# A change to a kernel

A Trainium2 kernel in Tile for eight cores. Each change is traced through the code before it is run; then its result is given, and at the end why.

## The inputs

From the reference program:

~~~python
D_MODEL = 1024
BATCH = 1
SEQ = 256
DEPTH = 2
ATTN_HEADS = 8
ATTN_HEAD_DIM = 64
ATTN_WIDTH = ATTN_HEADS * ATTN_HEAD_DIM
POOL_WINDOWS = (2, 4, 8, 16)
POOL_GROUPS = len(POOL_WINDOWS)
POOL_GROUP_DIM = 64
POOL_WIDTH = POOL_GROUPS * POOL_GROUP_DIM
SSM_GROUPS = 16
SSM_GROUP_DIM = 16
SSM_STATE = 64
SSM_WIDTH = SSM_GROUPS * SSM_GROUP_DIM
MIX_WIDTH = ATTN_WIDTH + POOL_WIDTH + SSM_WIDTH
Q_BLOCK = 128
Q_OFF = 0
K_OFF = Q_OFF + ATTN_WIDTH
V_OFF = K_OFF + ATTN_WIDTH
F_OFF = V_OFF + ATTN_WIDTH
P_OFF = F_OFF + ATTN_HEADS
S_OFF = P_OFF + POOL_WIDTH
N_IN = S_OFF + SSM_WIDTH
FFN_DIM = 2816
N_EXPERTS = 8
TOP_K = 2
EXPERT_DIM = 3584
N_DENSE = (DEPTH + 1) // 2
N_MOE = DEPTH // 2
RMS_EPS = 1e-6
DT_MIN = 1e-3
DT_MAX = 1e-1
NEG_INF = -1e30
kernel_name = "hybrid_fox_pool_s5_moe_trunk"
~~~

The reference program's inputs, by name, type and shape, before any split over the cores:

~~~text
x: bfloat16 [1, 256, 1024]
norm_mix_pre: bfloat16 [2, 1024]
norm_mix_post: bfloat16 [2, 1024]
norm_ffn_pre: bfloat16 [2, 1024]
norm_ffn_post: bfloat16 [2, 1024]
w_in: bfloat16 [2, 1024, 2056]
b_forget: bfloat16 [2, 8]
pool_w: bfloat16 [2, 4, 64, 64]
pool_scale: bfloat16 [2, 256]
ssm_a_re: bfloat16 [2, 16, 64]
ssm_a_im: bfloat16 [2, 16, 64]
ssm_b_re: bfloat16 [2, 16, 64, 16]
ssm_b_im: bfloat16 [2, 16, 64, 16]
ssm_c_re: bfloat16 [2, 16, 16, 64]
ssm_c_im: bfloat16 [2, 16, 16, 64]
ssm_d: bfloat16 [2, 16, 16]
ssm_log_dt: bfloat16 [2, 16]
ssm_w_glu: bfloat16 [2, 256, 256]
ssm_b_glu: bfloat16 [2, 256]
branch_norm_attn: bfloat16 [2, 512]
branch_norm_pool: bfloat16 [2, 256]
branch_norm_ssm: bfloat16 [2, 256]
w_out: bfloat16 [2, 1024, 1024]
ffn_w_gate: bfloat16 [1, 1024, 2816]
ffn_w_up: bfloat16 [1, 1024, 2816]
ffn_w_down: bfloat16 [1, 2816, 1024]
moe_router: bfloat16 [1, 1024, 8]
moe_w_gate: bfloat16 [1, 8, 1024, 3584]
moe_w_up: bfloat16 [1, 8, 1024, 3584]
moe_w_down: bfloat16 [1, 8, 3584, 1024]
~~~

## The kernel

This version passes the check below. Parts that the changes do not touch are left out, as marked.

~~~python
from contextlib import ExitStack
import ml_dtypes
import numpy as np
import concourse.bass as bass
from concourse import mybir
from concourse.kernels.custom_comms.mesh import tile_mesh_alltoall_device
BF = mybir.dt.bfloat16
F16 = mybir.dt.float16
F32 = mybir.dt.float32
ACT = mybir.ActivationFunctionType
ALU = mybir.AluOpType
AX = mybir.AxisListType
GROUPS = [list(range(8))]
EIGHT = ("core_a", "core_b", "hbm")
PAIRS = ("core_a", "core_b")
EPS = 1e-6
MAGIC = 12582912.0
ET = mybir.EngineType
LNEXP = "natural_log_exp_and_others"
SYNC = mybir.DependencyInfo(mybir.DependencyClass.Sync, mybir.DependencyReason.DATA)
def input_shard_spec():
    return {
# ... lines 23 to 40 left out
def _const_bf16():
    p = np.arange(128)
    ident = np.eye(128)
    tri = (p[:, None] <= p[None, :]).astype(np.float64)
    mask = np.where(p[None, :] <= p[:, None], 0.0, -1e30)
    branch = np.where(p < 64, 0, np.where(p < 96, 1, 2))
    width = np.where(p < 64, 512.0, 256.0)
    bones = (branch[:, None] == branch[None, :]) / width[None, :]
    ones = np.ones((128, 128))
    return np.concatenate([ident, tri, ones, mask, bones, ones / 1024.0], axis=1).astype(ml_dtypes.bfloat16)
def _pool_tables():
    t = np.arange(256)
    out = []
    for w in (2, 4, 8, 16):
        cnt = np.minimum(t + 1.0, w)
        a = ((t[None, :] <= t[:, None]) & (t[None, :] > t[:, None] - w)) / cnt[:, None] - np.eye(256)
        at = a.T
        out.append(np.concatenate([at[:128, :], at[128:, 128:]], axis=1))
    return np.concatenate(out, axis=0).astype(np.float16)
def _core_tables():
    out = np.zeros((8, 128, 16), np.float32)
    for r in range(8):
        e = r // 2 * 2
        out[r, :, 0:e] = 1.0
        out[r, :, 8:8 + e + 1] = 1.0
    return out.reshape(8 * 128, 16)
def kernel(tc, ins, outs):
# ... lines 68 to 78 left out
    ):
        def psA():
            return pp.tile([128, 512], F32, tag="pa", bufs=4, name="pa")
        def psD():
            return pp.tile([128, 512], F32, tag="pd", bufs=4, name="pd")
        def four_banks(tag):
            return [pp.tile([128, 512], F32, tag=tag, bufs=4, name="bank") for _ in range(4)]
        def clear(t, eng):
            if eng is nc.vector:
                eng.memset(t[:], 0.0)
            else:
                eng.activation(out=t[:], in_=iota.unsqueeze(1).to_broadcast([128, 2, 256]), func=ACT.Copy, scale=0.0)
        class Carve:
            def __init__(self):
                self.t, self.off = ap.tile([128, 2944], F32, tag="S", name="scr"), 0
            def __call__(self, n, dtype):
                w = n if dtype == F32 else (n + 1) // 2
                w = (w + 7) // 8 * 8
                a = self.t[:, self.off:self.off + w]
                self.off += w
                assert self.off <= 2944, self.off
                return a if dtype == F32 else a.bitcast(dtype)
        in_flight, resume, wgu, wd, big = [], [], [], [], {}
        def bulk(dst, src):
            d = nc.sync.dma_start(out=dst, in_=src)
            if len(in_flight) >= 4:
                tc.add_manual_dep(d.ins, in_flight[-4].ins.name, SYNC, reason="few bulk loads in flight")
            if resume:
                tc.add_manual_dep(d.ins, resume.pop().ins.name, SYNC, reason="behind an exchange")
            in_flight.append(d)
        def win_pieces(w, l):
            src = ins["w_in"][l].rearrange("(k p) n -> p k n", p=128)
            yield w[:, :, 264:296], src[:, :, bass.ds(pid * 32 + 1800, 32)]
            yield w[:, :, 256:257], src[:, :, bass.ds(pid + 1536, 1)]
            for dst, off in ((128, pid * 64 + 1024), (192, (pid // 2) * 64 + 1544), (0, pid * 64), (64, pid * 64 + 512)):
                yield w[:, :, dst:dst + 64], src[:, :, bass.ds(off, 64)]
        def new_win():
            return wp.tile([128, 8, 512], BF, tag="win", name="win")
        def wout_pieces(l):
            w = big["wout"] = wp.tile([128, 8, 1024], BF, tag="wout", name="wout")
            src = ins["w_out"][l]
            for lo, hi, p0, p1 in ((0, 512, 0, 64), (512, 768, 64, 96), (768, 1024, 96, 128)):
                rows = src[lo:hi, :].rearrange("(r p) n -> p r n", p=p1 - p0)
                n = 128 // (p1 - p0)
                for h in range(0, 8, n):
                    yield w[p0:p1, h:h + n, :], rows[:, h:h + n, :]
        def ffn_pieces():
            ffn = wp.tile([128, 8704], BF, tag="ffnw", name="ffn")
# ... lines 127 to 137 left out
        def gu_pieces(c):
            pair = [wp.tile([128, 8, 512], BF, tag=f"{key}{c}", name=f"w{c}") for key in ("moe_w_gate", "moe_w_up")]
            wgu.append(pair)
            for w, key in zip(pair, ("moe_w_gate", "moe_w_up")):
                for e in range(2):
                    lo, hi = max(512 * c, 1792 * e), min(512 * (c + 1), 1792 * (e + 1))
                    if lo >= hi:
                        continue
                    src = ins[key][0, e].rearrange("(k p) n -> p k n", p=128)[:, :, lo - 1792 * e:hi - 1792 * e]
                    step = 2 if hi - lo == 512 else 4
                    for k in range(0, 8, step):
                        yield w[:, k:k + step, lo - 512 * c:hi - 512 * c], src[:, k:k + step, :]
        def wd_pieces():
            src = ins["moe_w_down"][0].rearrange("e (k p) n -> p (e k) n", p=128)
            for n, tag in ((8, "ffnw"), (8, "wout"), (8, "tab"), (4, "win")):
                w = wp.tile([128, n, 1024], BF, tag=tag, name="wd")
                wd.extend((w, k) for k in range(n))
            for h in range(2):
                for k in range(0, 28, 2):
                    w, i = wd[k]
                    yield w[:, i:i + 2, 512 * h:512 * (h + 1)], src[:, k:k + 2, 512 * h:512 * (h + 1)]
# ... lines 159 to 172 left out
        def pump(n, after=None):
            if after is not None:
                resume.append(nc.scalar.copy(out=tick[0:after.shape[0]], in_=after))
            for _ in range(n):
                piece = next(queue, None)
                if piece is not None:
                    bulk(*piece)
        tick = cp.tile([128, 1], F32, name="tick")
        TT = nc.vector.tensor_tensor
        PT = nc.gpsimd.tensor_tensor
        C0 = Carve()
        hall0 = ap.tile([128, 8, 256], F16, tag="h4", bufs=2, name="hall")
        first = ExitStack()
        def open_gather(hall):
            return tc.collective(replica_groups=GROUPS, shared_outs=[hall[:, 0:4, :], hall[:, 4:8, :]], sems=2)
# ... lines 188 to 190 left out
        cb = cp.tile([128, 768], BF, name="cb")
        nc.scalar.dma_start(out=cb[:, 0:128], in_=cb_d[:, 0:128])
        idh = cp.tile([128, 128], F16, name="idh")
        nc.vector.memset(idh[:], 0.0)
        prow = cp.tile([128, 128], BF, name="prow")
# ... lines 196 to 198 left out
        ci = cp.tile([128, 264], F32, name="ci")
# ... lines 200 to 205 left out
        tab = wp.tile([128, 4096], F32, tag="tab", name="tab")
        wglu = tab[:, 0:2048].bitcast(BF).rearrange("p (l r n) -> p l r n", l=2, r=8)
        tab_at = [2048]
        def intab(n, dtype):
            w = n if dtype == F32 else n // 2
            a = tab[:, tab_at[0]:tab_at[0] + w]
            tab_at[0] += (w + 7) // 8 * 8
            assert tab_at[0] <= 4096
            return a if dtype == F32 else a.bitcast(dtype)
        braw = intab(128, BF).rearrange("p (l n h) -> p l n h", l=2, n=2)
        craw = intab(512, BF)[0:32].rearrange("p (l n h) -> p l n h", l=2, n=2)
        nc.vector.memset(braw, 0.0)
        nc.vector.memset(craw, 0.0)
        sp = cp.tile([128, 2, 4], BF, name="sp")
        for g in range(2):
            nc.gpsimd.dma_start(out=sp[64 * g:64 * g + 64, :, 2:3], in_=ins["ssm_log_dt"][:, g:g + 1].partition_broadcast(64))
        for n, key in enumerate(("ssm_a_re", "ssm_a_im")):
            (nc.scalar if n else nc.gpsimd).dma_start(out=sp[:, :, n:n + 1], in_=ins[key].rearrange("l g (p o) -> (g p) l o", o=1))
        for n, sfx in enumerate(("re", "im")):
            for g in range(2):
# ... lines 226 to 234 left out
        core = cp.tile([128, 16], F32, name="core")
# ... lines 236 to 239 left out
        xT = ap.tile([128, 8, 32], F32, name="xT")
        for k in range(8):
            if k % 4 == 0:
                pt = pp.tile([128, 4, 32], BF, tag="pa", bufs=4, name="ptx")
# ... lines 244 to 246 left out
        epst = cp.tile([128, 1], F32, name="epst")
        nc.vector.memset(epst[:], EPS)
        par = cp.tile([128, 128], F32, name="par")
        def load_par(lo, hi):
            ptp = pp.tile([128, 128], BF, tag="pa", bufs=4, name="ptp")
            nc.tensor.transpose(ptp[:, 0:hi - lo], prow[lo:hi, :], identb[lo:hi, lo:hi])
            nc.vector.tensor_copy(out=par[:, lo:hi], in_=ptp[:, 0:hi - lo])
        def gvec(n, l):
            return par[:, n * 16 + l * 8:n * 16 + l * 8 + 8]
        nc.scalar.preload_act_table_set(LNEXP)
        load_par(0, 16)
        def stay_warm(n):
            t = psD()
            for _ in range(n):
                nc.tensor.matmul(t[:], identb, cb[:, 0:512], start=True, stop=True)
        def over_t(v):
            return v.unsqueeze(2).to_broadcast([v.shape[0], 8, 32])
        def over_k(v):
            return v.unsqueeze(1).to_broadcast([v.shape[0], 8, 32])
        HALF = (slice(0, 4), slice(4, 8))
        def half_k(v):
            return v.unsqueeze(1).to_broadcast([v.shape[0], 4, 32])
        def half_t(v):
            return v.unsqueeze(2).to_broadcast([v.shape[0], 4, 32])
        def new_sq():
            return ap.tile([128, 8, 32], BF, tag="sq", bufs=2, name="sq")
        def new_xg():
            return ap.tile([128, 8, 32], F32, tag="xg", bufs=1, name="xg")
        def mean_of(sq, lhsT, ss=None, h=(0, 1)):
            ss = psA() if ss is None else ss
            for k in range(4 * h[0], 4 * h[-1] + 4):
                nc.tensor.matmul(ss[:, 0:32], lhsT, sq[:, k, :], start=(k == 0), stop=(k == 7))
            return ss
        def scale_add(t, r, dst):
            for ks in HALF:
                TT(out=t[:, ks, :], in0=t[:, ks, :], in1=half_k(r[:]), op=ALU.mult)
            for ks in HALF:
                TT(out=dst[:, ks, :], in0=xT[:, ks, :], in1=t[:, ks, :], op=ALU.add)
        def rstd_of(ss):
            r = ap.tile([128, 32], F32, tag="rstd", bufs=2, name="rstd")
            nc.scalar.activation(out=r[:], in_=ss[:, 0:32], func=ACT.Ln, bias=epst[:, 0:1])
            nc.scalar.activation(out=r[:], in_=r[:], func=ACT.Exp, scale=-0.5)
            return r
        def prenorm_gather(n, l, n_pump):
            hall = ap.tile([128, 8, 256], F16, tag="h4", bufs=2, name="hall")
            with open_gather(hall) as cc:
                send_gather(cc, hall, n, l, n_pump)
            return hall[:]
        def send_gather(cc, hall, n, l, n_pump=0, warm=10):
# ... lines 296 to 303 left out
            h = ap.tile([128, 8, 32], F16, tag="hown", bufs=1, name="hown")
# ... lines 305 to 331 left out
        def small(out, in_):
            nc.sync.dma_start(out=out, in_=in_)
            pump(1)
        sd = cp.tile([128, 4], BF, name="sd")
# ... lines 336 to 339 left out
        pw = cp.tile([64, 2, 32], BF, name="pw")
# ... lines 341 to 353 left out
        router = cp.tile([128, 8, 10], BF, name="router")
        rrow = ap.tile([128, 2, 2, 256], BF, tag="sel", name="rrow")[0:8].rearrange("p a b c -> p (a b c)")
        small(out=rrow, in_=ins["moe_router"][0].rearrange("(k p) e -> k (p e)", p=128))
        pump(1)
        spf = cp.tile([128, 2, 4], F32, name="spf")
# ... lines 359 to 361 left out
        sv = cp.tile([128, 2, 16], F32, name="sv")
        def col(i, n=1):
            return sv[:, :, i:i + n]
        def ts(out, in0, a, b, op0, op1, eng=nc.vector):
            eng.tensor_scalar(out=out, in0=in0, scalar1=a, scalar2=b, op0=op0, op1=op1)
        are, aim = spf[:, :, 0:1], spf[:, :, 1:2]
# ... lines 368 to 375 left out
        ph1 = wp.tile([128, 2, 2, 256], F32, tag="moe_w_gate6", name="ph1")
# ... lines 377 to 414 left out
        def scaled_c():
            cr = sv[:, :, 8:9].to_broadcast([128, 2, 32])
            cim = sv[:, :, 9:10].to_broadcast([128, 2, 32])
            for n in range(2):
                PT(out=ctmp[:, :, n, :], in0=cc2[:, :, 1 - n, :], in1=cim, op=ALU.mult)
            for n in range(2):
                PT(out=cc2[:, :, n, :], in0=cc2[:, :, n, :], in1=cr, op=ALU.mult)
            PT(out=cT[:, :, 0, :], in0=cc2[:, :, 0, :], in1=ctmp[:, :, 0, :], op=ALU.subtract)
            PT(out=cc2[:, :, 1, :], in0=cc2[:, :, 1, :], in1=ctmp[:, :, 1, :], op=ALU.add)
            ts(cT[:, :, 2, :], cc2[:, :, 1, :], -1.0, 0.0, ALU.mult, ALU.add, nc.gpsimd)
            ts(cT[:, :, 1, :], cT[:, :, 0, :], -1.0, 0.0, ALU.mult, ALU.add, nc.gpsimd)
        bT = intab(512, BF)[0:32].rearrange("p (l n h) -> p l n h", l=2, n=2)
        cT = intab(192, F16).rearrange("p (l n h) -> p l n h", l=2, n=3)
        dd = cp.tile([32, 2, 32], BF, name="dd")
        sdf = cp.tile([128, 4], F32, name="sdf")
        nc.gpsimd.tensor_copy(out=idh[:], in_=identb)
        def params_rest():
            nc.gpsimd.tensor_copy(out=sdf[0:32, 0:2], in_=sd[0:32, 0:2])
            nc.gpsimd.tensor_copy(out=sdf[64:96, 2:4], in_=sd[64:96, 2:4])
            for l in range(2):
                ts(dd[:, l, :], identb[0:32, 0:32], sdf[0:32, l:l + 1], 0.0, ALU.mult, ALU.add, nc.gpsimd)
        def mixer(l, hT, win, n_pump):
            def tok(k, b):
                return hT[:, k, 128 * b:128 * (b + 1)]
            C = Carve()
            mine = ap.tile([128, 256], F16, tag="mine", name="mine")
            uT = C(256, F16)[0:32]
            p_u, p_tok, p_qk = psA(), psA(), psA()
            for ks in (range(4), range(4, 8)):
                for k in ks:
                    nc.tensor.matmul(p_u[0:32, 0:256], win[:, k, 264:296], hT[:, k, :], start=(k == 0), stop=(k == 7))
                if ks[0]:
                    (nc.scalar.copy if l else nc.vector.tensor_copy)(out=uT, in_=p_u[0:32, 0:256])
                if ks[0] and l == 0:
                    ptb = pp.tile([32, 4, 128], BF, tag="pa", bufs=4, name="ptb")
# ... lines 450 to 453 left out
                for b in range(2):
                    for k in ks:
                        nc.tensor.matmul(
                            p_tok[:, 256 * b:256 * b + 129], tok(k, b), win[:, k, 128:257], start=(k == 0 and b == 0), stop=(k == 7 and b == 1)
                        )
            p_bu = psD()
# ... lines 460 to 464 left out
            if l == 0:
                ptc = pp.tile([128, 4, 32], BF, tag="pd", bufs=4, name="ptc")
# ... lines 467 to 470 left out
            z = ap.tile([128, 2], F32, tag="z", name="z")
            za = ap.tile([128, 2], F32, tag="za", name="za")
# ... lines 473 to 483 left out
            def two(n):
                return cs[:, l, n, :].unsqueeze(1).to_broadcast([128, 2, 256])
# ... lines 486 to 496 left out
            zs = ap.tile([128, 2, 2], F32, tag="zs", name="zs")
            zh = ap.tile([128, 2], F16, tag="zh", name="zh")
# ... lines 499 to 531 left out
            st = ap.tile([128, 6], F32, tag="st", name="st")
            dg = C(256, F16).rearrange("p (b n) -> p b n", b=2)
            spans = ((0, 128), (128, 256))
            def rowmax(b):
                lo, n = spans[b]
                nc.vector.tensor_reduce(out=st[:, b:b + 1], in_=p_s[b][:, 0:n], axis=AX.X, op=ALU.max, negate=True)
            def soft(b):
                lo, n = spans[b]
                nc.scalar.activation(
                    out=pr[:, lo:lo + n], in_=p_s[b][:, 0:n], func=ACT.Exp, bias=st[:, b:b + 1], accum_out=st[:, 2 + b:3 + b]
                )
            def diag(b):
                nc.vector.reciprocal(out=st[:, 4 + b:5 + b], in_=st[:, 2 + b:3 + b])
                ts(dg[:, b, :], identb, st[:, 4 + b:5 + b], 0.0, ALU.mult, ALU.add, nc.gpsimd)
            def scan(n):
                nc.vector.tensor_tensor_scan(
                    out=zz[:, n, :], data0=sv[:, l, 3:4].to_broadcast([128, 256]), data1=t1[:, n, :], initial=0.0, op0=ALU.mult, op1=ALU.add
                )
# ... lines 550 to 580 left out
            mix = ap.tile([128, 8, 32], F16, tag="mix", name="mix")
# ... lines 582 to 592 left out
            mf = ap.tile([128, 8, 32], F32, tag="mf", name="mf")
# ... lines 594 to 597 left out
            for h, ks in enumerate(HALF):
                for ro in range(4 * h, 4 * h + 4):
                    for r in range(8):
                        nc.tensor.matmul(
                            pg[h][:, ro % 4, :], wglu[96:128, l, r, 32 * ro:32 * ro + 32], mix[96:128, r, :], start=False, stop=(r == 7 and ro % 4 == 3)
                        )
                nc.scalar.activation(out=gz[:, ks, :], in_=pg[h], func=ACT.Tanh, scale=0.5)
# ... lines 605 to 614 left out
            mn = ap.tile([128, 8, 32], F16, tag="mn", name="mn")
# ... lines 616 to 622 left out
            for h, ks in enumerate(HALF):
                po = p_x[h][:, 0:128].rearrange("p (m t) -> p m t", m=4)
                for rh in range(2):
                    for m in range(4):
                        for r_ in range(4 * rh, 4 * rh + 4):
                            nc.tensor.matmul(
                                po[:, m, :],
                                wout[:, r_, 128 * (4 * h + m):128 * (4 * h + m + 1)],
                                mn[:, r_, :],
                                start=(m == 0 and r_ == 0),
                                stop=(m == 3 and r_ == 7),
                            )
                nc.scalar.activation(out=sq[:, ks, :], in_=po, func=ACT.Square)
# ... lines 636 to 639 left out
        def new_part():
            part = ap.tile([128, 2, 8, 4, 32], F16, tag="h4", bufs=2, name="part")
            return [part[:, h] for h in range(2)]
        class Halves:
            def __init__(self, rec):
                self.rec = rec.rearrange("p (h r f) -> p h r f", h=2, r=8)
                self.stack, self.inc = ExitStack(), []
                self.cc = self.stack.enter_context(tc.collective(replica_groups=GROUPS, shared_outs=[self.half(0), self.half(1)], sems=2))
            def half(self, h):
                return self.rec[:, h].rearrange("p r f -> p (r f)")
            def send(self, part):
                h = len(self.inc)
                self.inc.append(
                    self.cc.remote_dma_broadcast_einops(
                        self.half(h), part.rearrange("p s m t -> p (s m t)"), remote_sem=self.cc.sems[h], rearrange="R p (S f) -> S p (R f)"
                    )
                )
            def sum_norm_add(self, n, l, warm, dst=None):
                dst = xT[:] if dst is None else dst
                g = gvec(n, l)
                t, sq, ss = new_xg(), new_sq(), psA()
                for h in range(2):
# ... lines 662 to 671 left out
                    mean_of(sq, ones1k, ss, (h,))
                    stay_warm(5 if h else warm)
                scale_add(t, rstd_of(ss), dst)
        params_rest()
        mixer(0, hT, win, 9)
        hT = prenorm_gather(2, 0, 11)
        ptr = pp.tile([128, 8, 8], BF, tag="pa", bufs=4, name="ptr")
# ... lines 679 to 685 left out
        S = Carve()
        hid = S(768, F16).rearrange("p (m t) -> p m t", m=3)
        halves = Halves(S(2048, F16))
        for m, w in enumerate((128, 128, 96)):
# ... lines 690 to 694 left out
            sg = ap.tile([128, 256], F32, tag="sg", bufs=2, name="sg")
            nc.scalar.activation(out=sg[0:w], in_=p_a[0:w, 0:256], func=ACT.Silu)
            nc.vector.tensor_tensor(out=hid[0:w, m, :], in0=sg[0:w], in1=p_b[0:w, 0:256], op=ALU.mult)
        nc.scalar.preload_act_table_set(LNEXP)
        part = new_part()
        for m in range(8):
            p_c = psD()
            for k, w in enumerate((128, 128, 96)):
                nc.tensor.matmul(p_c[:, 0:256], ffd[0:w, k, 128 * m:128 * (m + 1)], hid[0:w, k, :], start=(k == 0), stop=(k == 2))
            src = p_c[:, 0:256].rearrange("p (s t) -> p s t", s=8)
            if m % 2 == 0:
                nc.scalar.activation(out=part[m // 4][:, :, m % 4, :], in_=src, func=ACT.Copy)
            else:
                nc.vector.tensor_copy(out=part[m // 4][:, :, m % 4, :], in_=src)
            if m % 4 == 3:
                halves.send(part[m // 4])
        pump(7, part[1][:, 0, 3, 0:1])
        stay_warm(4)
        halves.sum_norm_add(3, 0, 1)
        hT = prenorm_gather(0, 1, 13)
        mixer(1, hT, big["win1"], 14)
        hT = prenorm_gather(2, 1, 100)
        nc.scalar.preload_act_table_set("silu_and_others")
        gu = four_banks("pa")
        for t in gu:
            clear(t, nc.vector)
        htok = ap.tile([128, 2, 1024], BF, tag="h4", bufs=2, name="htok")
        p_l = psD()
        lg = ap.tile([128, 2, 10], F32, tag="lg", name="lg")
        for h in range(2):
            for b in range(2):
                for k in range(4 * h, 4 * h + 4):
                    nc.tensor.matmul(
                        p_l[:, 10 * b:10 * b + 10], hT[:, k, 128 * b:128 * (b + 1)], router[:, k, :], start=(k == 0 and b == 0), stop=(k == 7 and b == 1)
                    )
            if h:
                nc.vector.tensor_copy(out=lg[:], in_=p_l[:, 0:20].rearrange("p (b e) -> p b e", b=2))
            for b in range(2):
                p_h = pp.tile([128, 4, 128], F16, tag="pd", bufs=4, name="p_h")
                for k in range(4):
                    nc.tensor.transpose(p_h[:, k, :], hT[:, 4 * h + k, 128 * b:128 * (b + 1)], identh)
                nc.scalar.activation(
                    out=htok[:, b, 512 * h:512 * (h + 1)].rearrange("p (k n) -> p k n", k=4), in_=p_h[:], func=ACT.Copy
                )
        stay_warm(2)
        top = ap.tile([128, 2, 8], F32, tag="top", name="top")
        tmp = ap.tile([128, 2, 2, 8], F32, tag="tmp", name="tmp")
        ge = ap.tile([128, 2, 2, 8], F32, tag="ge", name="ge")
        rank = ap.tile([128, 4], F32, tag="rank", name="rank")
        gate = ap.tile([128, 2, 3], F32, tag="gate", name="gate")
        gateh = ap.tile([128, 2, 2], F16, tag="gateh", name="gateh")
        l8 = lg[:, :, 0:8].unsqueeze(2).to_broadcast([128, 2, 2, 8])
        le8 = lg[:, :, 8:10].unsqueeze(3).to_broadcast([128, 2, 2, 8])
        lower = core[:, 0:16].rearrange("p (e j) -> p e j", e=2).unsqueeze(1).to_broadcast([128, 2, 2, 8])
        TT(out=tmp[:], in0=l8, in1=le8, op=ALU.is_equal)
        TT(out=ge[:], in0=l8, in1=le8, op=ALU.is_gt)
        TT(out=tmp[:], in0=tmp[:], in1=lower, op=ALU.mult)
        nc.vector.max(out=top[:, 0, :], in_=lg[:, 0, 0:8])
        TT(out=tmp[:], in0=tmp[:], in1=ge[:], op=ALU.add)
        nc.vector.max(out=top[:, 1, :], in_=lg[:, 1, 0:8])
        nc.vector.tensor_reduce(out=rank[:], in_=tmp[:].rearrange("p b e j -> p (b e) j"), axis=AX.X, op=ALU.add)
        selh = ap.tile([128, 4], F16, tag="selh", name="selh")
        ts(selh[:], rank[:], 1.5, 0.0, ALU.is_lt, ALU.add)
        p_p = psD()
        for b in range(2):
            nc.tensor.matmul(p_p[:, 4:6], onesb, selh[:, 2 * b:2 * b + 2], start=(b == 0), stop=(b == 1))
        nc.tensor.matmul(p_p[:, 0:4], tri256[:, 0:128], selh[:], start=True, stop=False)
        nc.tensor.matmul(p_p[:, 2:4], onesb, selh[:, 0:2], start=False, stop=True)
        stay_warm(2)
        off = ap.tile([128, 4], F32, tag="off", name="off")
        ts(off[:], selh[:], -1000.0, 1000.0, ALU.mult, ALU.add)
        pos = ap.tile([128, 4], F32, tag="pos", name="pos")
        cnt = ap.tile([128, 4], mybir.dt.int32, tag="cnt", name="cnt")
        TT(out=pos[:], in0=p_p[:, 0:4], in1=off[:], op=ALU.add)
        ts(cnt[:, 0:2], p_p[:, 4:6], 1.0, 0.0, ALU.max, ALU.add)
        sel = ap.tile([128, 2, 2, 256], BF, tag="sel", name="sel")
        def select(e, b):
            ts(sel[:, e, b, :], iota1, pos[:, 2 * b + e:2 * b + e + 1], 0.0, ALU.is_equal, ALU.add)
        select(0, 0)
        select(0, 1)
        high = ap.tile([128, 2], F32, tag="high", name="high")
        ts(high[:], cnt[:, 0:2], 128.5, 255.0, ALU.is_gt, ALU.mult)
        ts(cnt[:, 2:4], high[:], 1.0, 0.0, ALU.add, ALU.add)
        regs = [nc.tensor.shape_register(e) for e in range(4)]
        def load_count(e):
            n_sel = nc.values_load(
                cnt[0:1, e:e + 1],
                engines=[ET.PE],
                min_val=1,
                max_val=256,
                skip_runtime_bounds_check_because="a count of at most 256 tokens, raised to at least 1 on the vector engine",
            )
            nc.tensor.move_shape([regs[e]], [[(1, n_sel)]])
        load_count(0)
        def mm_n(e, o, lhsT, rhs, start, stop):
            nc.tensor.matmul(o.shape_from_register(regs[e]), lhsT, rhs.shape_from_register(regs[e]), start=start, stop=stop)
        S = Carve()
        hs = [S(2048, BF).rearrange("p (k c) -> p k c", k=8) for _ in range(2)]
        y = [t.bitcast(F16) for t in hs]
        hid0 = S(1024, BF).rearrange("p (m c) -> p m c", m=4)
        def gather(e, q, banks):
            if True:
                for k in range(2):
                    for b in range(2):
                        mm_n(
                            e,
                            banks[q][:, 256 * k:256 * (k + 1)],
                            htok[:, b, 128 * (2 * q + k):128 * (2 * q + k + 1)],
                            sel[:, e, b, :],
                            b == 0,
                            b == 1,
                        )
                (nc.vector.tensor_copy if q % 2 else nc.scalar.copy)(
                    out=hs[e][:, 2 * q:2 * q + 2, :], in_=banks[q][:].rearrange("p (k c) -> p k c", k=2)
                )
        hid = []
        def gate_up(m):
            e = m // 14
            cw, mo = wgu[m // 4], 128 * (m % 4)
            p_a = gu[m % 4]
            for g in range(2):
                for k in range(8):
                    mm_n(e, p_a[:, 256 * g:256 * (g + 1)], cw[g][:, k, mo:mo + 128], hs[e][:, k, :], k == 0, k == 7)
            sg = ap.tile([128, 256], F32, tag="sg", bufs=2, name="sg")
            nc.scalar.activation(out=sg[:], in_=p_a[:, 0:256], func=ACT.Silu)
            TT(out=hid[m], in0=sg[:], in1=p_a[:, 256:512], op=ALU.mult)
        selT = ap.tile([128, 2, 2, 256], BF, tag="selT", name="selT")
        gcol = ap.tile([128, 4], F32, tag="gcol", name="gcol")
        hid1 = wp.tile([128, 16, 256], BF, tag="moe_w_gate0", name="hid1")
        hid2 = wp.tile([128, 8, 256], BF, tag="moe_w_up0", name="hid2")
        for q in range(4):
            gather(0, q, gu)
        dn = four_banks("pd")
        def spread(m):
            if m in (1, 2):
                select(1, m - 1)
            elif m == 3:
                TT(out=gate[:, :, 2:3], in0=top[:, :, 0:1], in1=top[:, :, 1:2], op=ALU.add)
                ts(gate[:, :, 0:2], lg[:, :, 8:10], 2.0, 0.0, ALU.mult, ALU.add)
                TT(out=gate[:, :, 0:2], in0=gate[:, :, 0:2], in1=gate[:, :, 2:3].to_broadcast([128, 2, 2]), op=ALU.subtract)
                nc.scalar.activation(out=gate[:, :, 0:2], in_=gate[:, :, 0:2], func=ACT.Tanh, scale=0.5)
                ts(gateh[:], gate[:, :, 0:2], 0.5, 0.5, ALU.mult, ALU.add)
            elif m in (4, 5, 6, 7):
                clear(dn[m - 4], nc.vector if m % 2 else nc.scalar)
                if m > 4:
                    load_count(m - 4)
            elif m in (8, 9, 10, 11):
                gather(1, m - 8, dn)
            elif m in (14, 16):
                e = (m - 14) // 2
                pt = dn[2 * e][:, 0:256].bitcast(BF).rearrange("p (j t) -> p j t", j=2)
                for j in range(2):
                    for b in range(2):
                        nc.tensor.transpose(pt[:, j, 128 * b:128 * (b + 1)], sel[:, e, b, 128 * j:128 * (j + 1)], identb)
                nc.vector.tensor_copy(out=selT[:, e], in_=pt)
                for j in range(2):
                    for b in range(2):
                        nc.tensor.matmul(
                            dn[2 * e + 1][:, j:j + 1], sel[:, e, b, 128 * j:128 * (j + 1)], gateh[:, b, e:e + 1], start=(b == 0), stop=(b == 1)
                        )
                nc.vector.tensor_copy(out=gcol[:, 2 * e:2 * e + 2], in_=dn[2 * e + 1][:, 0:2])
        for m in range(28):
            hid.append(hid0[:, m, :] if m < 4 else hid1[:, m - 4, :] if m < 20 else hid2[:, m - 20, :])
            gate_up(m)
            spread(m)
        nc.scalar.preload_act_table_set(LNEXP)
        yT = wp.tile([128, 2, 2, 1024], F16, tag="moe_w_gate1", name="yT")
        part = new_part()
        rec = wp.tile([128, 2048], F16, tag="moe_w_up1", name="rec")
        halves = Halves(rec[:])
        def turn(e, m0):
            for j in range(2):
                pt = pp.tile([128, 256], F16, tag="pa", bufs=4, name="pt")
                for m in range(2):
                    nc.tensor.transpose(pt[:, 128 * m:128 * (m + 1)], y[e][:, m0 + m, 128 * j:128 * (j + 1)], identh)
                o, scale = yT[:, e, j, 128 * m0:128 * m0 + 256], gcol[:, 2 * e + j:2 * e + j + 1]
                if j:
                    nc.scalar.activation(out=o, in_=pt[:], func=ACT.Copy, scale=scale)
                else:
                    ts(o, pt[:], scale, 0.0, ALU.mult, ALU.add)
        def scatter(m0):
            p_c = [psA(), psA()]
            for e in range(2):
                for m in range(2):
                    o = p_c[m][:, 0:256]
                    lo = 128 * (m0 + m)
                    nc.tensor.matmul(o, yT[:, e, 0, lo:lo + 128], selT[:, e, 0, :], start=(e == 0), stop=False)
                    mm_n(2 + e, o, yT[:, e, 1, lo:lo + 128], selT[:, e, 1, :], False, e == 1)
            for m in range(2):
                src = p_c[m][:, 0:256].rearrange("p (s t) -> p s t", s=8)
                (nc.vector.tensor_copy if m else nc.scalar.copy)(out=part[m0 // 4][:, :, m0 % 4 + m, :], in_=src)
            if m0 % 4 == 2:
                halves.send(part[m0 // 4])
        def down(e, m, k0=0, k1=14):
            o = dn[m % 4][:, 256 * e:256 * (e + 1)]
            for k in range(k0, k1):
                w, i = wd[14 * e + k]
                mm_n(e, o, w[:, i, 128 * m:128 * (m + 1)], hid[14 * e + k], k == 0, k == 13)
            if k1 == 14:
                (nc.scalar.copy if m % 2 else nc.vector.tensor_copy)(out=y[e][:, m, :], in_=o)
        for h in range(2):
            for e in range(2):
                late = 12 if h and e else 0
                for k in range(0, late, 2):
                    for m in range(4, 8):
                        down(e, m, k, k + 2)
                    if k == 2:
                        turn(0, 6)
                for m in range(4 * h, 4 * h + 4):
                    down(e, m, late)
                    if m % 4 == 2:
                        turn(e, m - 2)
                    elif m % 4 == 0 and (e or h) and not late:
                        turn(1 - e, m + 2 if e else m - 2)
                    elif m % 4 == 1 and h and not e:
                        scatter(0)
                    elif m % 4 == 3 and h and not e:
                        scatter(2)
                    elif m == 7:
                        scatter(4)
        turn(1, 6)
        scatter(6)
        xo = ap.tile([128, 8, 32], BF, tag="xo", name="xo")
        halves.sum_norm_add(3, 1, 4, xo[:])
        ob = Carve()(1024, BF)[0:32, :].rearrange("p (h f) -> p h f", h=4)
        oall = [wp.tile([32, 8, 256], BF, tag=t, name="oall") for t in ("wout", "win", "moe_w_gate2", "moe_w_up2")]
        with tc.collective(replica_groups=GROUPS, shared_outs=[t[:] for t in oall], sems=4) as cc:
            inc = []
            for q in range(4):
                p_o = pp.tile([128, 256], BF, tag="pa", bufs=4, name="p_o")
                for k in range(2):
                    nc.tensor.transpose(p_o[0:32, 128 * k:128 * (k + 1)], xo[:, 2 * q + k, :], identb)
                (nc.scalar.copy if q % 2 else nc.vector.tensor_copy)(out=ob[:, q, :], in_=p_o[0:32, :])
                inc.append(cc.remote_dma_broadcast_einops(oall[q][:], ob[:, q, :], remote_sem=cc.sems[q], repeat="R p f -> S p R f"))
            for q in range(4):
                cc.wait_inc(cc.sems[q], inc[q], acquire=[oall[q][:]])
                nc.sync.dma_start(out=out[0].rearrange("(r p) f -> p r f", p=32)[:, :, 256 * q:256 * (q + 1)], in_=oall[q][:])
~~~

## The check

Each version is built for the chip and then run in the instruction-level simulator with its race detector on. The run must end, and the outputs must be finite and agree with the reference within bounds. A version can fail by a data race, a semaphore race, a deadlock, NaN or inf, wrong values, a read of memory that it has not written, or a refusal by the build. The simulator fills memory that was never written with NaN and refuses most reads of bytes that still belong to an earlier tile. Tile gives a tile its slot at its first write; tiles of one tag take their slots in the order in which the code first writes them, while other ready work may be reordered; a deadlock over slots is found when the kernel is built. The race detector takes semaphore waits and drains, with what follows from them, as order. Queue order serves between TensorE's matmuls and transposes, except in the row-tile case below; on another engine it does not order a compute instruction's write after an earlier compute instruction's read, whatever the distance. It also counts as data races, when nothing orders them, two engines on one PSUM bank and 32-partition quadrant, reads included; two matmuls from different row tiles of one tiling mode into one bank and quadrant; and two Pool instructions in which different Q7 cores both read or both write the same 16 partitions, the cores being counted from each operand's start partition. A wait on an engine's compute instruction covers its earlier compute instructions. Most reads of SBUF or PSUM bytes last written under another tensor's name are refused, padding included.

## Change 1, to the kernel above

~~~diff
--- before.py
+++ after.py
@@ -894,22 +894,22 @@
                 (nc.scalar.copy if m % 2 else nc.vector.tensor_copy)(out=y[e][:, m, :], in_=o)
         for h in range(2):
             for e in range(2):
-                late = 12 if h and e else 0
+                late = 12 if h else 0
                 for k in range(0, late, 2):
                     for m in range(4, 8):
                         down(e, m, k, k + 2)
-                    if k == 2:
+                    if e and k == 2:
                         turn(0, 6)
+                    elif k == 0 and not e:
+                        turn(1, 2)
+                    elif k in (4, 8) and not e:
+                        scatter(k // 2 - 2)
                 for m in range(4 * h, 4 * h + 4):
                     down(e, m, late)
                     if m % 4 == 2:
                         turn(e, m - 2)
-                    elif m % 4 == 0 and (e or h) and not late:
-                        turn(1 - e, m + 2 if e else m - 2)
-                    elif m % 4 == 1 and h and not e:
-                        scatter(0)
-                    elif m % 4 == 3 and h and not e:
-                        scatter(2)
+                    elif m == 0 and e:
+                        turn(0, 2)
                     elif m == 7:
                         scatter(4)
         turn(1, 6)
~~~

### Trace

1. The hunk, in order.
- `late = 12 if h else 0`: the split k loop now also runs for h=1, e=0. It touches banks `dn[0..3]`, columns 0:256.
- `if e and k == 2`: `turn(0, 6)` is limited to e=1.
- `elif k == 0 and not e: turn(1, 2)`: reads `y[1]`, writes `yT`, takes a "pa" bank.
- `elif k in (4, 8) and not e: scatter(k // 2 - 2)`: reads `yT`, `selT`; takes "pa" banks; writes `part[0]`; may send.
- In the m loop, the branch with `m % 4 == 0 and (e or h) and not late` and the two `h and not e` scatter branches are removed. `elif m == 0 and e: turn(0, 2)` replaces them, and `elif m == 7: scatter(4)` stays.

2. The split accumulation for e=0. In the trip h=1, e=0, `for k in range(0, late, 2)` takes k = 0, 2, ..., 10, and each trip calls `down(0, m, k, k + 2)` for m = 4..7 on `dn[0]`, `dn[1]`, `dn[2]`, `dn[3]`.
At k=0 the first matmul has `k == 0` as start; the rest have start false up to `down(0, m, 12)`, which covers k=12 and 13 and stops at `k == 13`. Does the interleaving over four banks break a sum? Each bank holds one open group, columns 0:256. The other half, columns 256:512, belongs to `down(1, m)`, closed in h=0. The Trainium skill's PSUM page says that `first_mm` clears bits over the bank but not data, so the closed half suffers nothing. That question closes on one open group per bank.

3. Is `y[0][:, m, :]` copied once? `if k1 == 14` is true only in `down(0, m, 12)`, whose default k1 is 14; the split calls have k1 at most 12. The copy out of `dn[m % 4]` comes once per m, after the last matmul of its group. Then e=1 opens columns 256:512 of the same banks at its k=0, after the e=0 groups are closed. Closed.

4. `turn(1, 2)` at h=1, e=0, k=0 reads `y[1][:, 2]` and `y[1][:, 3]`. Both were written in h=0, e=1 by `down(1, 2)` and `down(1, 3)`, which come earlier in the code. It writes `yT[:, 1, j, 256:512]`. Its "pa" tiles are short-lived, and the copies that release them need the transposes and `gcol`, which is written earlier in the code. Closed.

5. `scatter(0)` at k=4: `4 // 2 - 2` is 0. It reads `yT` columns 0:256 for e=0 and e=1. `turn(0, 0)` ran at h=0, e=0, m=2, and `turn(1, 0)` at h=0, e=1, m=2. Both are present.
`scatter(2)` at k=8: `8 // 2 - 2` is 2. It reads columns 256:512, from `turn(0, 2)` and `turn(1, 2)`. The first is now reached by `elif m == 0 and e`, at h=0, e=1, m=0; in h=1 m starts at 4, so it runs once. `m0 % 4 == 2` then sends `part[0]`, whose slots 0..3 are written by scatter(0) and scatter(2). Closed.

6. The m loop of h=1, e=0, by hand. m=4: `down(0, 4, 12)`, no branch (`m == 0` is false). m=5: `down(0, 5, 12)`, no branch. m=6: `down(0, 6, 12)`, then `turn(0, 4)`, which reads `y[0]` rows 4 and 5 and writes `yT[:, 0, j, 512:768]`.
m=7: `down(0, 7, 12)`; `m % 4 == 2` is false; `m == 0 and e` is false; `elif m == 7` is true. So `scatter(4)` runs with e=0. Before the change, the branch `elif m % 4 == 3 and h and not e` caught this trip and ran `scatter(2)`, so `m == 7` was reached only for e=1. That branch is gone and the last one has no test of e.

7. What does this early `scatter(4)` read? For its e=0 pass, `yT[:, 0, 0, lo:lo + 128]` with lo = 512 and 640 is covered by `turn(0, 4)`. For its e=1 pass it reads `yT[:, 1, 0, 512:768]` and, through `mm_n`, `yT[:, 1, 1, 512:768]`. The writer of those is `turn(1, 4)`.
Calls of turn with e=1 so far: `turn(1, 0)` (columns 0:256) and `turn(1, 2)` (columns 256:512). `turn(1, 4)` comes only at h=1, e=1, m=6, after `down(1, 6, 12)`. Its input `y[1][:, 4:6]` does not exist yet either: `down(1, 4)` and `down(1, 5)` are only started in the next e trip. So no earlier instruction writes the columns.

8. Could those bytes hold something legal? `yT` is `wp.tile([128, 2, 2, 1024], F16, tag="moe_w_gate1")`, 8192 bytes per partition. The earlier tile of that tag is the gate weight chunk from `gu_pieces(1)`, `[128, 8, 512]` BF, also 8192 bytes. The region for e=1, j=0, columns 512:768 starts at byte 4096 + 1024 = 5120, inside the former weights. `yT` got its slot at its first write in `turn(0, 0)`, but that write does not cover these bytes. They were last written under the weight tile's name, and the check refuses a read of such bytes.

9. Does dataflow ordering rescue the read? The matmul is traced before `turn(1, 4)`, so the later write is a write after read that waits for it; it cannot move ahead. The read takes place on every schedule.

10. Remaining effects. The early call writes `part[1]` slots 0 and 1, does not send (`4 % 4` is 0), and the second `scatter(4)` at e=1 rewrites them before `scatter(6)` sends. The number of sends stays two, so the semaphore counts do not change. `turn(0, 6)` at e=1, k=2 finds `y[0]` rows 6 and 7 written. The "pa" tiles of the extra call have their copies as last readers, so no slot cycle is seen.
`turn(1, 6)` and `scatter(6)` after the loops are unaltered.

11. Weighing: the split accumulation, the moved turns and scatters 0 and 2 are sound. The one fault is the extra `scatter(4)` at h=1, e=0, m=7, which reads `yT[:, 1, :, 512:768]` before any write under that name, on bytes that still carry the weight tile. It is certain and would be met before any output is compared, so the forecast is a refused read of another tile's data.

Verdict before the run: it reads memory that it has not written, or goes out of bounds (chance of passing: 3 in 100).

### Result

The version read memory that it had not written, or went out of bounds.

~~~text
concourse.bass_interp.WorkerFailure: Worker process crashed during simulation: 1 (exit code 1), 2 (exit code 1), 3 (exit code 1), 4 (exit code 1), 5 (exit code 1), 6 (exit code 1), 7 (exit code 1), 8 (exit code 1)
Worker 1 raised RuntimeError: Attempt to read data for sbuf tensor yT_2144 (id: 157) accessed memory that's potentially conflicting with
- w1_473 (line 139, id: 44)
(The other workers' errors are in this exception's `raised`, and on stderr.)
~~~

## Trying a fix

Steps 6 to 8 found this fault: `yT_2144` is the tile read in `scatter(4)` at h=1, e=0, m=7, and `w1_473` is the `gu_pieces(1)` weight tile of tag `moe_w_gate1`. The repair must keep `elif m == 7` to the e=1 trip, after `turn(1, 4)`.

~~~diff
--- before.py
+++ after.py
@@ -911,5 +911,5 @@
                     elif m == 0 and e:
                         turn(0, 2)
-                    elif m == 7:
+                    elif m == 7 and e:
                         scatter(4)
         turn(1, 6)
~~~

With `e` in the test, `scatter(4)` runs once, at h=1, e=1, m=7, after `turn(0, 4)` and `turn(1, 4)` have written columns 512:768. Each `turn` and `scatter` then runs exactly once, and both sends keep their order. The refusal may have hidden a second fault in the split e=0 sum or in the "pa" slots, but each bank has one open group and each "pa" tile has its copy as last reader, so that risk looks small. Chance of passing: 94 in 100.

The patched version passed the check.

The run confirms that limiting `elif m == 7` to e=1 removes the refused read, and that no second fault shows in the simulator; the patched version was not run on a chip. The patch cures the fault, adds no order and gives up no part of the change, only a redundant early call. Another place in the code would be `scatter(4)` straight after the loops, before `turn(1, 6)`, with the branch deleted; since h=1, e=1, m=7 is the last trip, the order of the instructions would be the same.

## Why change 1 failed

The rule, stated by the check, is that most reads of bytes last written under another tensor's name are refused; a slot taken at a tile's first write does not make its other bytes readable. Before the change the removed branch `elif m % 4 == 3 and h and not e` protected these lines, because it caught the e=0 trip at m=7.

By the code, a chip would take old weight bits there as F16 operands of the matmuls and copy the sums into `part[1]`, but the second `scatter(4)` rewrites those slots before `scatter(6)` sends them. The final values would then likely be unharmed; not run.

The trace in hindsight. Step 7 decided it, by listing the calls of `turn` with e=1 made so far; step 8 named the earlier owner, and the message confirms that tile. Both hold. The patched version keeps the split accumulation, the moved turns and scatters 0 and 2, so its pass bears out steps 2 to 5 together in the simulator, though no run tested them one by one. The trace named no second fault, and none showed.

To carry over. When a branch is removed from an `elif` chain inside nested loops, list the trips it used to catch and follow each to the next branch that now takes it, checking that the data read there has been written.
